# Two-layer model: four-branch mixers, dense feed-forward, then top-two expert mixture

A Trainium2 kernel in Tile, and a series of changes to it. Each change is traced through the code, then its result is given.

The kernel runs 256 tokens of width 1024 through a mixer and a dense feed-forward block, then through a second mixer and a mixture of eight experts. Weights stream through a ring of 8 KiB SBUF chunks loaded from the sync queue; TensorE multiplies into PSUM, ScalarE and VectorE evacuate and split results into high and low parts, and GpSimd does some elementwise sums. `residual_tokens` routes the tokens and leaves counts in `cnt` and slot positions in `posm`; `moe` gathers tokens by one-hot matmuls with `disp`, runs seven passes of 512 hidden columns per expert, and scatters into `acc`. Each expert's count selects one of five code versions through `tc.If`, and every version consumes the same weight blocks. Dependencies between tracked tiles become semaphores, and a tile's space is released only after all its accessors.

## The inputs

The reference program's inputs, by name, type and shape:

~~~text
x: float32 [1, 256, 1024]
positions: int32 [1, 256]
w_in: float32 [2, 1024, 8608]
b_gate: float32 [2, 4096]
sc_conv: float32 [2, 3, 512]
cf_conv: float32 [2, 31, 512]
cf_conv_bias: float32 [2, 512]
cf_ln_g: float32 [2, 512]
cf_ln_b: float32 [2, 512]
mla_q_norm: float32 [2, 256]
mla_w_uq: float32 [2, 256, 768]
mla_kv_norm: float32 [2, 128]
mla_w_ukv: float32 [2, 128, 1024]
w_branch: float32 [2, 4, 512, 1024]
w_out: float32 [2, 1024, 1024]
ln_mix_g: float32 [2, 1024]
ln_mix_b: float32 [2, 1024]
ln_ffn_g: float32 [2, 1024]
ln_ffn_b: float32 [2, 1024]
ffn_w_gate: float32 [1, 1024, 3584]
ffn_w_up: float32 [1, 1024, 3584]
ffn_w_down: float32 [1, 3584, 1024]
router_w: float32 [1, 1024, 8]
exp_w_gate: float32 [1, 8, 1024, 3584]
exp_w_up: float32 [1, 8, 1024, 3584]
exp_w_down: float32 [1, 8, 3584, 1024]
~~~

## The kernel

This version passes the check below. Parts that the changes do not touch are left out, as marked.

~~~python
import math
from collections import deque
import numpy as np
import concourse.bass as bass
import concourse.tile as tile
from concourse import mybir
F32 = mybir.dt.float32
F32R = mybir.dt.float32r
BF16 = mybir.dt.bfloat16
I32 = mybir.dt.int32
AF = mybir.ActivationFunctionType
OP = mybir.AluOpType
AX = mybir.AxisListType
ET = mybir.EngineType
PSUM = bass.MemoryType.PSUM
D = 1024
S = 256
KD = D // 128
DEPTH = 2
HEADS = 8
CHUNK = 64
NOPE, ROPE = 64, 32
DFF = 3584
FT = DFF // 128
FC = DFF // 512
NE = 8
ALPHA = float((2 * DEPTH) ** 0.25)
LN_EPS, RMS_EPS = 1e-5, 1e-6
CB = 16
SC0, CF0, CQ0, CKV0, KR0, SB0, GT0 = 0, 1536, 2560, 2816, 2944, 2976, 4512
SCT, CFT = 3, 31
BR_ORDER = (0, 2, 1, 3)
AHEAD = 1
V_GATE, V_SC, V_CF, V_CFB, V_CFG, V_CFBB = 0, 32, 44, 168, 172, 176
V_QN, V_KN, V_LMG, V_LMB, V_LFG, V_LFB, NV = 180, 182, 183, 191, 199, 207, 215
K_FREQ, K_SIGN, K_LNE, K_RMSE, K_HPI, K_LNE4, K_LNEA, NK = 0, 1, 2, 3, 4, 5, 6, 8
def _mixer_plan(l):
    w = ("w_in", l)
    p = []
    def unit(name, cols, src=w, k=KD):
        p.append((name, "S", src, k, np.asarray(cols)))
    def run(a):
        return np.arange(a, a + 128)
    p.append(("head", "K", [w] * 3, KD, [run(CQ0), run(CQ0 + 128), run(CKV0)]))
    kr = np.arange(KR0, KR0 + 32)
    unit("kr", np.tile(kr, 4))
    unit("krs", np.tile(np.roll(kr, 16), 4))
# ... lines 48 to 100 left out
def _blocks(item):
    _, mode, _, k, cols = item
    return 32 if mode == "R" else k * len(cols) if mode == "K" else k * len(cols) // 128
PLAN = _plan()
NBLK = sum(_blocks(i) for i in PLAN)
NCH = NBLK // CB
NDENSE = sum(_blocks(i) for i in PLAN if i[0] not in ("egu", "ed"))
# ... lines 108 to 121 left out
    def source(src):
        m = a[src[0]]
        for j in src[1:]:
            m = m[j]
        return m
    def take(src, cols):
        m = source(src)
        if np.array_equal(cols, np.arange(cols[0], cols[0] + len(cols))):
            return m[:, cols[0]:cols[0] + len(cols)]
        return np.concatenate([m[:, j:j + 1] for j in cols], axis=1)
# ... lines 132 to 140 left out
def _cols(v, n):
    return v.reshape(n, 128).T
# ... lines 143 to 160 left out
def _constants():
    k = np.zeros((128, NK), np.float32)
    f = 1.0 / (np.float32(10000.0) ** (np.arange(16, dtype=np.float32) * np.float32(2.0 / ROPE)))
    k[:, K_FREQ] = np.tile(f.astype(np.float32), 8)
    k[:, K_SIGN] = np.tile(np.repeat(np.float32([-1.0, 1.0]), 16), 4)
# ... lines 166 to 171 left out
RAW_BUFS, HL_BUFS, MORE_BUFS = 5, 4, 9
PB, RAMP = 4, 0
class Stream:
# ... lines 175 to 181 left out
    def mark(self):
        return self.loaded, self.split, self.pos, self.item
    def back(self, m):
        self.loaded, self.split, self.pos, self.item = m
    def load(self, n=CB):
        if self.loaded < NBLK:
            c, o = divmod(self.loaded, CB)
            s = slice(o * 128, (o + n) * 128)
            self.nc.sync.dma_start(self.raw[(c + 1) % RAW_BUFS][:, s], self.w[c][:, s])
            self.loaded += n
# ... lines 192 to 202 left out
    def widen(self, more):
        c = self.pos // CB
        self.first, self.limit = c, NBLK
        self.ring = [self.raw[(c + 1 + i) % RAW_BUFS] for i in range(RAW_BUFS)] + more
        self.refill()
    def plain(self, n):
        c, o = divmod(self.pos, CB)
        assert o + n <= CB
        self.pos += n
        return self.ring[(c - self.first) % len(self.ring)][:, o * 128:(o + n) * 128]
    def refill(self):
        while self.loaded < min(NBLK, (self.pos // CB + len(self.ring)) * CB):
            c = self.loaded // CB
            self.nc.sync.dma_start(self.ring[(c - self.first) % len(self.ring)], self.w[c])
            self.loaded += CB
    def begin(self, name):
        assert PLAN[self.item][0] == name, (PLAN[self.item], name)
        self.item += 1
# ... lines 221 to 228 left out
def trunk(tc, xt_d, pos_d, w_d, vec_d, rw_d, rows_d, cst_d, out):
    nc = tc.nc
    V, A, P, G = nc.vector, nc.scalar, nc.tensor, nc.gpsimd
    with tc.tile_pool(name="const", bufs=1) as cp, \
            tc.tile_pool(name="xp", bufs=1) as xp, \
            tc.tile_pool(name="ring", bufs=1) as ring, \
            tc.manual_schedule():
        raws = [ring.tile([128, CB * 128], F32, name=f"raw{i}") for i in range(RAW_BUFS)]
        parts = tc.tile_pool(name="parts", bufs=1)
        hl = parts.__enter__()
        whis = [hl.tile([128, CB * 128], F32R, name=f"whi{i}") for i in range(HL_BUFS)]
        wlos = [hl.tile([128, CB * 128], F32R, name=f"wlo{i}") for i in range(HL_BUFS)]
# ... lines 241 to 247 left out
        kc = cp.tile([128, NK], F32, name="kc")
        nc.sync.dma_start(kc, cst_d)
        vec = cp.tile([128, DEPTH, NV], F32, name="vec")
        nc.sync.dma_start(vec, vec_d.rearrange("l p v -> p l v"))
        cos = cp.tile([128, S], F32, name="cos")
        sin = cp.tile([128, S], F32, name="sin")
        posi = cos.bitcast(I32)
        nc.sync.dma_start(posi, bass.AP(tensor=pos_d.tensor, offset=pos_d.offset, ap=[[0, 128], [1, S]]))
        rw = cp.tile([128, KD, NE], F32, name="rw")
        nc.sync.dma_start(rw, rw_d)
        while st.loaded < (RAW_BUFS - 1) * CB:
            st.load()
        def split_to(h, lo, src):
            A.activation(h, src, AF.Copy)
            V.tensor_tensor(lo, src, h.bitcast(F32), OP.subtract)
        xs = [xp.tile([128, KD, S], F32R, name=n) for n in ("xh", "xl")]
# ... lines 264 to 268 left out
        ones = cp.tile([128, 128], F32, name="ones")
        V.memset(ones, 1.0)
        jp = cp.tile([128, 128], I32, name="jp")
        G.iota(jp, pattern=[[1, 128]], base=0, channel_multiplier=-1)
        ident = cp.tile([128, 128], F32, name="ident")
        V.tensor_scalar(ident, jp, 0.0, None, op0=OP.is_equal)
        low = cp.tile([128, 128], F32, name="low")
        V.tensor_scalar(low, jp, 0.0, None, op0=OP.is_lt)
        upp = cp.tile([128, 128], F32, name="upp")
        V.tensor_scalar(upp, jp, 0.0, None, op0=OP.is_gt)
        identb = cp.tile([128, 128], BF16, name="identb")
        V.tensor_copy(identb, ident)
        strictb = cp.tile([128, 128], BF16, name="strictb")
        V.tensor_scalar(strictb, jp, 0.0, -1e30, op0=OP.is_le, op1=OP.mult)
        chunkb = cp.tile([128, CHUNK], BF16, name="chunkb")
        V.memset(chunkb[:CHUNK], -1e30)
        V.memset(chunkb[CHUNK:], 0.0)
        small = {n: cp.tile([128] + d, t, name=n) for n, d, t in (
            ("rgb", [2, KD, NE], F32), ("rsum", [2, NE], F32), ("gbs", [2, NE], F32), ("sts", [2, 2, 6], F32),
            ("mv", [2, 2], F32), ("rs", [2], F32), ("nmr", [2], F32), ("lg", [2, NE], F32), ("rev", [NE], F32),
            ("mx", [2, 2], F32), ("oh", [2, 2, NE], F32), ("tmp8", [2, NE], F32), ("rr", [2], F32),
            ("sel", [2, NE], F32), ("cnt", [NE], I32), ("disp0", [2, 2, 128], F32R),
            ("posm", [2, NE], F32), ("wt", [2, 2], F32), ("comb", [2, NE], F32))}
        iota = cp.tile([128, 128], F32, name="iota")
        G.iota(jp, pattern=[[1, 128]], base=0, channel_multiplier=0)
        V.tensor_copy(iota, jp)
        V.tensor_scalar(small["rev"], iota[:, :NE], -1.0, float(NE), op0=OP.mult, op1=OP.add)
        hgate = cp.tile([128, DEPTH, 32], F32, name="hgate")
        V.tensor_scalar(hgate, vec[:, :, V_GATE:V_GATE + 32], 0.5, None, op0=OP.mult)
        def rope_tables():
            r, n = sin, cos
            V.tensor_copy(r, posi)
            V.tensor_scalar(r, r, kc[:, K_FREQ:K_FREQ + 1], None, op0=OP.mult)
            magic = 12582912.0
            V.tensor_scalar(n, r, float(np.float32(1.0 / (2 * math.pi))), magic, op0=OP.mult, op1=OP.add)
# ... lines 304 to 324 left out
        def split_half(h, lo, src):
            A.activation(h, src, AF.Copy, scale=0.5)
            V.scalar_tensor_tensor(lo, src, 0.5, h.bitcast(F32), op0=OP.mult, op1=OP.subtract)
        def new_hl():
            return [[t[:, j] for j in range(KD)] for t in
                    (xp.tile([128, KD, S], F32R, name="xh"), xp.tile([128, KD, S], F32R, name="xl"))]
        def rejoin(j, c, h, lo):
            G.tensor_tensor(c[:, j], h[j].bitcast(F32), lo[j].bitcast(F32), OP.add)
# ... lines 333 to 347 left out
        def finish(g):
            for lane in lanes:
                while g in lane:
                    step(lane)
        def unit(name, rh, rl, k, pool, late=None):
            tick(k)
            st.begin(name)
            ps = pool.tile([128, S], F32, name="A")
# ... lines 356 to 363 left out
        def first_units(n, rh, rl, pool):
            st.begin("head")
            ps = [pool.tile([128, S], F32, name="A") for _ in range(n)]
# ... lines 367 to 373 left out
        def rstds_of(sums, eps, pool, name):
            ts = [pool.tile([128, S], F32, name=name) for _ in sums]
# ... lines 376 to 380 left out
        def residual_units(name, rh, rl, k, X, pa, pt, bp, tp, l, g0, b0, al, eps):
            la = bp.tile([128, 3, S], F32, name="at0")
            lb = bp.tile([128, 3, S], F32, name="at1")
            s1, s2, mu = (la[:, i] for i in range(3))
            m2, rs = lb[:, 0], lb[:, 1]
            C = [X[:, j] for j in range(KD)]
            def center(j):
                V.tensor_tensor(C[j], C[j], mu, OP.subtract)
            def square(j):
                q = sq[j] = tp.tile([128, S], F32, name="tmp")
                A.activation(q, C[j], AF.Square)
# ... lines 392 to 398 left out
            def tail_sums(j):
                P.matmul(t1, ones, C[j], start=False, stop=j == KD - 1)
                P.matmul(t2, ones, sq[j], start=False, stop=j == KD - 1)
            def early_sums():
                P.matmul(t1, ones, s1, start=True, stop=False)
                P.matmul(t2, ones, s2, start=True, stop=False)
                tail_sums(5)
                tail_sums(6)
            sq = {}
            for j in range(KD):
# ... lines 409 to 412 left out
                elif j == 7:
                    t1, t2 = (pt.tile([128, S], F32, name="T") for _ in range(2))
# ... lines 415 to 421 left out
                elif j == 2:
                    part = pt.tile([128, S], F32, name="T")
# ... lines 424 to 443 left out
            def shift(j):
                V.tensor_tensor(C[j], C[j], mu, OP.subtract)
# ... lines 446 to 451 left out
            def mult(j):
                V.tensor_tensor(C[j], C[j], rs, OP.mult)
                A.activation(nh[j], C[j], AF.Identity, scale=vec[:, l, g0 + j:g0 + j + 1],
                             bias=vec[:, l, b0 + j:b0 + j + 1])
            mult(0)
            for j in range(KD):
                if j + 1 < KD:
                    mult(j + 1)
                if j < 3:
                    shift(j + 5)
                V.tensor_scalar(C[j], C[j], vec[:, l, g0 + j:g0 + j + 1], vec[:, l, b0 + j:b0 + j + 1],
                                op0=OP.mult, op1=OP.add)
                V.tensor_tensor(nl[j], C[j], nh[j].bitcast(F32), OP.subtract)
            return nh, nl
        def one_hot(dst, posm, iota, p):
            for t in range(2):
                V.tensor_tensor(dst[:, t], iota[:, None, :].to_broadcast([128, 2, 128]),
                                posm[:, t, 2 * p:2 * p + 2, None].to_broadcast([128, 2, 128]), OP.is_equal)
        def residual_tokens(name, rh, rl, k, X, mp, pa, pb, pt, al):
            R = {n: small[n] for n in small}
            lg, mx, oh, sel, tmp, rr = (R[n] for n in ("lg", "mx", "oh", "sel", "tmp8", "rr"))
            mv, rs, nmr, wt = R["mv"], R["rs"], R["nmr"], R["wt"]
            C = [X[:, j] for j in range(KD)]
            for i, c in enumerate((V_LMG, V_LMB)):
                G.tensor_tensor(R["rgb"][:, i], rw, vec[:, 1, c:c + KD, None].to_broadcast([128, KD, NE]), OP.mult)
            V.memset(lg, 0.0)
            def toks(j):
# ... lines 479 to 484 left out
            for j in range(KD):
                ps = unit(name, rh, rl, k, pa)
                if j == 0:
                    h = pb.tile([128, 2, 512], F32, name="B")
                    raw = [[h[:, 0], h[:, 1]], [pt.tile([128, 512], F32, name="T") for _ in range(2)]]
                    lp = pt.tile([128, 2, NE], F32, name="T")
# ... lines 491 to 498 left out
                elif j == 3:
                    sp = pa.tile([128, 2, NE], F32, name="A")
# ... lines 501 to 513 left out
            A.activation(rs, mv[:, :, 1], AF.Sqrt, bias=kc[:, K_LNE4:K_LNE4 + 1])
            def wide(a):
                return a[:, :, None].to_broadcast([128, 2, NE])
            def both(a):
                return a[:, None, :].to_broadcast([128, 2, NE])
# ... lines 519 to 522 left out
            nx = mp.tile([128, 2, D], F32, name="merged")
            nh = xp.tile([128, 2, D], F32R, name="xh")
            nl = xp.tile([128, 2, D], F32R, name="xl")
            parts = [(b, t, slice(b * 512, b * 512 + 512)) for b in range(2) for t in range(2)]
            def norm(b, t, s):
                A.activation(nx[:, t, s], raw[b][t], AF.Identity, scale=rs[:, t:t + 1], bias=nmr[:, t:t + 1])
                A.activation(nh[:, t, s], nx[:, t, s], AF.Copy)
            def low_part(b, t, s):
                V.tensor_tensor(nl[:, t, s], nx[:, t, s], nh[:, t, s].bitcast(F32), OP.subtract)
            norm(*parts[0])
# ... lines 533 to 536 left out
            for i in range(2):
# ... lines 538 to 542 left out
                if i == 0:
                    V.scalar_tensor_tensor(lg, oh[:, 0], -1e30, lg, op0=OP.mult, op1=OP.add)
            V.tensor_tensor(sel, oh[:, 0], oh[:, 1], OP.add)
            pp = pa.tile([128, 3, NE], F32, name="A")
            P.matmul(pp[:, 0], upp, sel[:, 0], start=True, stop=True)
            P.matmul(pp[:, 1], upp, sel[:, 1], start=True, stop=False)
            P.matmul(pp[:, 1], ones, sel[:, 0], start=False, stop=True)
            P.matmul(pp[:, 2], ones, sel[:, 0], start=True, stop=False)
            P.matmul(pp[:, 2], ones, sel[:, 1], start=False, stop=True)
            low_part(*parts[0])
            low_part(*parts[1])
            V.tensor_scalar(R["posm"], sel, -1000.0, 1000.0, op0=OP.mult, op1=OP.add)
            V.tensor_tensor(R["posm"], R["posm"], pp[:, :2], OP.add)
            one_hot(small["disp0"], small["posm"], iota, 0)
            V.tensor_copy(R["cnt"], pp[:, 2])
            norm(*parts[2])
            norm(*parts[3])
            low_part(*parts[2])
            low_part(*parts[3])
            return nh, nl, wide
        def mixer(l, xh, xl, hl):
            def v1(c):
                return vec[:, l, c:c + 1]
            with tc.tile_pool(name=f"mp{l}", bufs=1) as mp, tc.tile_pool(name=f"mt{l}", bufs=2) as mt, \
                    tc.tile_pool(name=f"pa{l}", bufs=3, space=PSUM) as pa, \
                    tc.tile_pool(name=f"pb{l}", bufs=1, space=PSUM) as pb, \
                    tc.tile_pool(name=f"pt{l}", bufs=3, space=PSUM) as pt:
                def plain(name, k=KD, rh=xh, rl=xl):
                    return unit(name, rh, rl, k, pa)
                def rms(groups, hs, ls):
                    yield
                    sums = []
                    for srcs, sqs, g0, n in groups:
                        sm = pt.tile([128, S], F32, name="T")
# ... lines 577 to 592 left out
                def branch_tiles(n):
                    br[n] = (mp.tile([128, 4, S], F32R, name=f"bh{n % 3}"),
                             mp.tile([128, 4, S], F32R, name=f"bl{n % 3}"))
                    return br[n]
                ch, cl = branch_tiles(2)
                early = mp.tile([128, 6, S], F32, name="merged")
# ... lines 599 to 603 left out
                lanes[0] += [rq]
                def rope(dst, a, b):
                    G.tensor_tensor(a, a, cos, OP.mult)
                    G.tensor_tensor(b, b, sin, OP.mult)
                    G.tensor_tensor(dst, a, b, OP.add)
                def pair(names, k, dst, rh, rl):
                    src = []
                    for nm, tg in zip(names, ("ra", "rb")):
                        t = mt.tile([128, S], F32, name=tg)
# ... lines 613 to 616 left out
                kr = mp.tile([128, S], F32, name="kr")
                krp = pair(("kr", "krs"), KD, kr, xh, xl)
                def rope_key():
                    rope(*krp)
                    yield
                rkey = rope_key()
                lanes[0].append(rkey)
                def moving(name, dst, rh, rl, k):
                    tick(4 * k)
                    st.begin(name)
                    ps = [pa.tile([128, 512], F32, name="A") for _ in range(2)]
# ... lines 628 to 644 left out
                def stick():
                    h_, l_ = branch_tiles(3)
                    sbq, sbk, sbv = sb
                    Z, L, N = {}, {}, {}
                    def scores(u):
                        z = Z[u] = pb.tile([128, 2, 512], F32, name="B")
# ... lines 651 to 660 left out
                    def soft(u):
                        ll = L[u] = mp.tile([128, 2, 384], F32, name="at0")
                        A.activation(ll, Z[u][:, :, :384], AF.Abs)
                        A.activation(ll, ll, AF.Exp, scale=-1.0)
                        A.activation(ll, ll, AF.Ln, bias=1.0)
                    def logs(u):
                        nls = N[u] = mp.tile([128, 2, 384], F32, name="at1")
# ... lines 668 to 673 left out
                    def sums(u):
                        nls, ll = N[u], L[u]
                        for i in range(2):
                            sm = pt.tile([128, 384], F32, name="T")
# ... lines 678 to 681 left out
                    def probs(u):
                        A.activation(N[u], L[u], AF.Exp)
                    def values(u):
                        attend(sbv, N[u], u)
                    def store(u):
                        split_to(h_[:, u], l_[:, u], O[u])
                    yield from pipeline((scores, soft, logs, sums, probs, values, store),
                                        (0, 2, 3, 5, 6, 8, 9), 6, 4)
                O = {}
                def attend(v, pT, u):
                    o = O[u] = pt.tile([128, S], F32, name="T")
# ... lines 693 to 699 left out
                qn = mp.tile([128, 4, S], F32, name="qa")
                qr = mp.tile([128, 2, S], F32, name="qr")
                kn = mp.tile([128, 4, S], F32, name="ka")
                vm = mp.tile([128, 2, 512], F32, name="va")
                scale = (NOPE + ROPE) ** -0.5
                def latent():
# ... lines 706 to 710 left out
                    Z, M, E, T = {}, {}, {}, {}
                    def scores(u):
                        s = Z[u] = pb.tile([128, 2, 512], F32, name="B")
# ... lines 714 to 730 left out
                    def top(u):
                        m = M[u] = mt.tile([128, 4, 4], F32, name="m")
                        for b, (c0, c1) in enumerate(blocks):
                            V.tensor_reduce(m[:, 0, 2 * b:2 * b + 2], Z[u][:, :, c0:c1], AX.X, OP.max)
                        V.tensor_scalar(m[:, 1], m[:, 0], -scale, None, op0=OP.mult)
                    def exps(u):
                        e = E[u] = mp.tile([128, 2, 384], F32, name="at0")
# ... lines 738 to 743 left out
                    def recip(u):
                        V.reciprocal(M[u][:, 3], M[u][:, 2])
                    def norm(u):
                        e = E[u]
                        for b, (c0, c1) in enumerate(blocks):
                            for i in range(2):
                                j = 2 * b + i
                                A.activation(e[:, i, c0:c1], e[:, i, c0:c1], AF.Copy, scale=M[u][:, 3, j:j + 1])
                    def turn(u):
                        pT = T[u] = mp.tile([128, 2, 384], F32, name="at1")
                        for i in range(2):
                            t = pt.tile([128, 384], F32, name="T")
                            for b in range(3):
                                P.transpose(t[:, b * 128:b * 128 + 128], E[u][:, i, b * 128:b * 128 + 128], ident)
                            A.activation(pT[:, i], t, AF.Copy)
                    def values(u):
                        attend(vm, T[u], u)
                    def store(u):
                        split_to(h_[:, u], l_[:, u], O[u])
                    yield from pipeline((scores, top, exps, recip, norm, turn, values, store),
                                        (0, 1, 2, 3, 4, 6, 7, 8), 5, 4)
                PADC = CFT - 1
                conv = mp.tile([128, 8 * S + 4 * PADC], F32, name="cc")
# ... lines 767 to 769 left out
                def conf():
# ... lines 771 to 779 left out
                    sm = pt.tile([128, S], F32, name="T")
# ... lines 781 to 785 left out
                    vr = pt.tile([128, S], F32, name="T")
                    for j in range(4):
                        sq = mt.tile([128, S], F32, name="tmp")
# ... lines 789 to 793 left out
                    for j in range(4):
                        V.tensor_tensor(ca[:, j], ca[:, j], rs, OP.mult)
                        A.activation(ca[:, j], ca[:, j], AF.Identity, scale=v1(V_CFG + j), bias=v1(V_CFBB + j))
                        e = mt.tile([128, S], F32, name="tmp")
# ... lines 798 to 801 left out
                for j in range(4):
                    a = plain("cfv")
                    e = mt.tile([128, S], F32, name="sg", bufs=AHEAD + 1)
# ... lines 805 to 822 left out
                for j in range(4):
                    c = plain("scc")
                    ct = mt.tile([128, S], F32, name="sg", bufs=AHEAD + 1)
                    A.activation(ct, c, AF.Copy)
                    u = mt.tile([128, SCT - 1 + S], F32, name="rs")
# ... lines 828 to 830 left out
                    y = mt.tile([128, S], F32, name="tmp")
# ... lines 832 to 836 left out
                merged = mp.tile([128, KD, S], F32, name="merged")
                owners = {1: cg, 2: lg}
                mh = ml = None
                for pos, n in enumerate(BR_ORDER):
                    def gate(d, e):
                        ps = plain("gate")
                        A.activation(e, ps, AF.Tanh, scale=0.5,
                                     bias=hgate[:, l, n * 8 + d:n * 8 + d + 1])
                    if pos == 3:
                        mhl = [[mp.tile([128, 4, S], F32R, name=f"b{c}{i}") for i in (1, 2)] for c in "hl"]
                        mh, ml = ([t[:, i] for t in ts for i in range(4)] for ts in mhl)
                        X = mp.tile([128, 8 * S + 4 * PADC], F32, name="cc")
                        X = X[:, :KD * S].rearrange("p (j s) -> p j s", j=KD)
                    es = {}
                    for d in range(-AHEAD, 8):
                        if d + AHEAD < 8:
                            e = es[d + AHEAD] = mt.tile([128, S], F32, name="sg", bufs=AHEAD + 1)
# ... lines 854 to 869 left out
                    if pos == 0:
                        finish(lg)
                        sb = (mp.tile([128, 4, S], F32, name="qa"), mp.tile([128, 4, S], F32, name="ka"),
                              mp.tile([128, 2, 512], F32, name="va"))
# ... lines 874 to 883 left out
        def dense_ffn(l, xh, xl):
            with tc.tile_pool(name="fp", bufs=1) as fp, tc.tile_pool(name="ft", bufs=2) as ft, \
                    tc.tile_pool(name="fpa", bufs=6, space=PSUM) as pa, \
                    tc.tile_pool(name="fpt", bufs=2, space=PSUM) as pt:
                hh = fp.tile([128, FT, S], F32R, name="hh")
                hl_ = fp.tile([128, FT, S], F32R, name="hl")
                hhs, hls = ([t[:, i] for i in range(FT)] for t in (hh, hl_))
                X = fp.tile([128, KD, S], F32, name="X")
                for j in range(KD):
                    rejoin(j, X, xh, xl)
                head = first_units(4, xh, xl, pa)
                for j in range(FT):
                    g = head[2 * j] if j < 2 else unit("fg", xh, xl, KD, pa)
                    s = ft.tile([128, S], F32, name="s")
                    A.activation(s, g, AF.Silu)
                    u = head[2 * j + 1] if j < 2 else unit("fu", xh, xl, KD, pa)
                    V.tensor_tensor(s, s, u, OP.mult)
                    split_to(hh[:, j], hl_[:, j], s)
                return residual_units("fd", hhs, hls, FT, X, pa, pt, fp, ft, l, V_LFG, V_LFB, ALPHA, K_LNE)
        xh, xl = mixer(0, xh, xl, True)
        xh, xl = dense_ffn(0, xh, xl)
        tokens = mixer(1, xh, xl, False)
        parts.__exit__(None, None, None)
        moe(tc, st, xp, tokens, small, iota, one_hot, ident, split_to, rows_d, vec, kc, out)
def moe(tc, st, xp, tokens, small, iota, one_hot, ident, split_to, rows_d, vec, kc, out):
    nc = tc.nc
    V, A, P, G = nc.vector, nc.scalar, nc.tensor, nc.gpsimd
    xth, xtl, wide = tokens
    cnt, posm, comb, oh, mx, wt, tmp = (small[n] for n in ("cnt", "posm", "comb", "oh", "mx", "wt", "tmp8"))
    with tc.tile_pool(name="more", bufs=1) as more, tc.tile_pool(name="ep", bufs=1) as ep, \
            tc.tile_pool(name="eb", bufs=1, space=PSUM) as eb:
        st.widen([more.tile([128, CB * 128], F32, name=f"more{i}") for i in range(MORE_BUFS)])
        ENGINES = [ET.PE, ET.Activation, ET.DVE, ET.SP]
        bank = [eb.tile([128, 512], F32, name=f"b{i}") for i in range(8)]
        acc = ep.tile([128, 2, D], F32, name="acc")
        rows = ep.tile([128, 2, D], F32, name="rows")
        ys = [ep.tile([128, 2, 512], F32R, name=nm) for nm in ("yh", "yl")]
        ys2 = [ep.tile([128, 2, 512], F32R, name=nm) for nm in ("y2h", "y2l")]
        h, h2, u1, u2, u3 = (ep.tile([128, 512], F32, name=nm) for nm in ("h", "h2", "u1", "u2", "u3"))
        hs = [ep.tile([128, 4, 256], F32, name=f"hs{i}") for i in range(2)]
        xs = [ep.tile([128, KD, 128], F32, name=f"xs{i}") for i in range(3)]
        xs2 = ep.tile([128, KD, 128], F32, name="xsb")
        disp = [small["disp0"], ep.tile([128, 2, 2, 128], F32R, name="disp1")]
        dt = [ep.tile([128, 2, 128], F32R, name=f"dt{i}") for i in range(2)]
        key = ep.tile([128, 128], F32, name="key")
        d2 = ep.tile([128, 2, 128], F32R, name="d2")
        dt2 = ep.tile([128, 2, 128], F32R, name="dt2")
        def load_rows(i):
            A.dma_start(rows, bass.AP(tensor=rows_d.tensor, offset=rows_d.offset + i * D,
                                      ap=[[0, 128], [D, 2], [1, D]]))
        def start_acc():
            for t in range(2):
                G.tensor_tensor(acc[:, t], xth[:, t].bitcast(F32), xtl[:, t].bitcast(F32), OP.add)
                G.tensor_tensor(acc[:, t], acc[:, t], rows[:, 0], OP.mult)
                G.tensor_tensor(acc[:, t], acc[:, t], rows[:, 1], OP.add)
        def weights():
            V.tensor_tensor(wt[:, 1], mx[:, 1], mx[:, 0], OP.subtract)
            A.activation(wt[:, 1], wt[:, 1], AF.Exp)
            V.tensor_scalar(wt[:, 0], wt[:, 1], 1.0, None, op0=OP.add)
            V.reciprocal(wt[:, 0], wt[:, 0])
            V.tensor_scalar(wt[:, 0], wt[:, 0], 1.0 / ALPHA, None, op0=OP.mult)
            V.tensor_tensor(wt[:, 1], wt[:, 1], wt[:, 0], OP.mult)
            V.tensor_tensor(comb, oh[:, 0], wide(wt[:, 0]), OP.mult)
            V.tensor_tensor(tmp, oh[:, 1], wide(wt[:, 1]), OP.mult)
            V.tensor_tensor(comb, comb, tmp, OP.add)
        def features(ps, k, dst, act=False):
            g, b = (vec[:, 1, c + k:c + k + 1] for c in (V_LMG, V_LMB))
            if act:
                A.activation(dst, ps, AF.Identity, scale=g, bias=b)
            else:
                V.tensor_scalar(dst, ps, g, b, op0=OP.mult, op1=OP.add)
        def gather(p, banks):
            for q in range(4):
                ps = banks[q % len(banks)].rearrange("p (d j c) -> p d j c", d=2, j=2)
                for d in range(2):
                    k = 2 * q + d
                    for i, src in enumerate((xth, xtl)):
                        for t in range(2):
                            P.matmul(ps[:, d], src[:, t, k * 128:k * 128 + 128], disp[p % 2][:, t],
                                     start=i == t == 0, stop=i == t == 1)
                yield
                for j in range(2):
                    for d in range(2):
                        features(ps[:, d, j], 2 * q + d, xs[(2 * p + j) % 3][:, 2 * q + d], p > 0 or j > 0)
                yield
        def turn_dispatch(dst, src, ps):
            ps = ps[:, :256].rearrange("p (t c) -> p t c", t=2)
            for t in range(2):
                P.transpose(ps[:, t], src(t).bitcast(F32), ident)
            A.activation(dst, ps, AF.Copy)
        def add(t, e, ps, ns=(0, 1)):
            for p, n in zip(ps, ns):
                s = slice(n * 512, n * 512 + 512)
                V.scalar_tensor_tensor(acc[:, t, s], p, comb[:, t, e:e + 1], acc[:, t, s],
                                       op0=OP.mult, op1=OP.add)
        def scatter(e, t, banks, ns=(0, 1), d=None, y=None):
            d, y = d or dt[e % 2], y or ys
            for p, n in zip(banks, ns):
                P.matmul(p, d[:, t], y[0][:, n], start=True, stop=False)
                P.matmul(p, d[:, t], y[1][:, n], start=False, stop=True)
            add(t, e, banks, ns)
        def foresee(e):
            if e < NE:
                tc.mark_branch_hint_location(f"usual{e}", "LikelyTaken", ENGINES)
        def expert(e, fold, second):
            x = xs[e % 3]
            big, quad = second == 128, second == 32
            width = 64 + (32 if quad else 0) if fold else 128
            tb, y = bank[2], bank[3:5]
            y2 = bank[6:8] if big else bank[5:7]
            aux = bank[:1] if big else bank[2:3] if quad else bank[5:7]
            half = [slice(0, 64), slice(64, 128)]
            fin = e == NE - 1
            def quarter(c):
                return slice(32 * c, 32 * c + 32)
            def two(ps, s, w, first, last):
                for c in half:
                    P.matmul(ps[c], s[:, c], w, start=first, stop=last)
            def gather2():
                if fold:
                    V.tensor_copy(d2.rearrange("p t (c j) -> p t c j", c=4),
                                  disp[e // 2 % 2][:, :, e % 2, None, 64:96].bitcast(F32)
                                  .to_broadcast([128, 2, 4, 32]))
                    return x[:, :, 64:96]
                if quad:
                    V.tensor_scalar(key.rearrange("p (c j) -> p c j", c=4),
                                    iota[:, None, :32].to_broadcast([128, 4, 32]), 128.0, None, op0=OP.add)
                else:
                    V.tensor_scalar(key, iota, 128.0, None, op0=OP.add)
                V.tensor_tensor(d2, key[:, None, :].to_broadcast([128, 2, 128]),
                                posm[:, :, e:e + 1].to_broadcast([128, 2, 128]), OP.is_equal)
                return xs2[:, :, :second]
            def fetch():
                ps = [bank[6 + k // 4][:, k % 4 * 128:k % 4 * 128 + second] for k in range(KD)]
                for k in range(KD):
                    for i, src in enumerate((xth, xtl)):
                        for t in range(2):
                            P.matmul(ps[k], src[:, t, k * 128:k * 128 + 128], d2[:, t, :second],
                                     start=i == t == 0, stop=i == t == 1)
                for k in range(KD):
                    features(ps[k], k, xs2[:, k, :second], quad)
            def up(i, hooks):
                st.begin("egu")
                w = []
                for k in range(KD):
                    first, last = k == 0, k == KD - 1
                    w.append([st.plain(4) for _ in range(2)])
                    if fold:
                        for c, m in zip(half, w[k]):
                            P.matmul(bank[0][c], x[:, k, :64], m, start=first, stop=last)
                    else:
                        for b, m in zip(bank, w[k]):
                            two(b, x[:, k], m, first, last)
                    if big:
                        for b, m in zip((bank[2], bank[5]), w[k]):
                            two(b, x2[:, k], m, first, last)
                    if not quad:
                        st.refill()
                    for f in hooks.get(k, ()):
                        f()
                if quad:
                    for k in range(KD):
                        for c, m in enumerate(w[k]):
                            q = quarter(2 * (k % 2) + c)
                            P.matmul(bank[7][q], x2[:, k], m, start=k < 2, stop=k >= KD - 2)
                    st.refill()
            def act(i):
                if fold:
                    A.activation(h[:64], bank[0][:64], AF.Silu)
                    A.activation(u1[:64], bank[0][64:], AF.Copy)
                else:
                    A.activation(h, bank[0], AF.Silu)
                if quad:
                    q = slice(64, 96) if fold else slice(0, 32)
                    d, v = (h, u1) if fold else (h2, u2)
                    near, far = (64, 0) if fold else (0, 64)
                    A.activation(d[q], bank[7][far:far + 32], AF.Copy)
                    V.tensor_tensor(d[q], d[q], bank[7][near:near + 32], OP.add)
                    A.activation(v[q], bank[7][32:64], AF.Copy)
                    A.activation(u3[q], bank[7][96:], AF.Copy)
                    V.tensor_tensor(v[q], v[q], u3[q], OP.add)
                    A.activation(d[q], d[q], AF.Silu)
                elif big:
                    A.activation(h2, bank[2], AF.Silu)
            def mul(i):
                if fold:
                    V.tensor_tensor(h[:width], h[:width], u1[:width], OP.mult)
                else:
                    V.tensor_tensor(h, h, bank[1], OP.mult)
                    if quad:
                        V.tensor_tensor(h2[:32], h2[:32], u2[:32], OP.mult)
                    elif big:
                        V.tensor_tensor(h2, h2, bank[5], OP.mult)
            def turn_block(src, n, ps, dst):
                for b in range(4):
                    P.transpose(ps[:, b * n:b * n + n], src[:n, b * 128:b * 128 + 128], ident[:n, :n])
                A.activation(dst, ps[:, :4 * n].rearrange("p (f c) -> p f c", f=4), AF.Copy)
            def turn(i):
                turn_block(h, width, bank[0] if big else tb, hs[i % 2][:, :, :width])
                if not fold and second:
                    turn_block(h2, second, bank[2] if big else bank[7], hs[i % 2][:, :, 128:128 + second])
            def down(i, hooks):
                st.begin("ed")
                a = hs[i % 2]
                first, last = i == 0, i == FC - 1
                late = fin and last
                w = []
                def main(f, n):
                    if fold:
                        P.matmul(y[n][half[(f + n) % 2]], a[:, f, :64], w[f][n], start=first and f < 2,
                                 stop=last and f > 1)
                    else:
                        two(y[n], a[:, f, :128], w[f][n], first and f == 0, last and f == 3)
                    if big:
                        two(y2[n], a[:, f, 128:], w[f][n], first and f == 0, last and f == 3)
                def quarters():
                    c = 64 if fold else 128
                    for n in range(2):
                        for f in range(4):
                            P.matmul(y2[n][quarter(f)], a[:, f, c:c + 32], w[f][n], start=first, stop=last)
                if quad and last:
                    w += [[st.plain(4) for _ in range(2)] for _ in range(4)]
                    quarters()
                    if not late:
                        for n in range(2):
                            split_to(ys2[0][:, n], ys2[1][:, n], y2[n])
                for f in range(4):
                    if len(w) == f:
                        w.append([st.plain(4) for _ in range(2)])
                    if not late:
                        for n in range(2):
                            main(f, n)
                        if not quad:
                            st.refill()
                    for k in hooks.get(f, ()):
                        k()
                if late:
                    for n in range(2):
                        for f in range(4):
                            main(f, n)
                        evac(n)
                if quad and not last:
                    quarters()
                st.refill()
            def evac(n):
                split_to(ys[0][:, n], ys[1][:, n], y[n])
            x2 = gather2() if second else None
            if big:
                fetch()
            ds = disp[e // 2 % 2][:, :, e % 2]
            bg = None
            for i in range(FC):
                if i == FC - 1:
                    foresee(e + 1)
                hooks = {}
                if i and not big:
                    hooks[6 if i == 1 and quad else 3] = [lambda: turn(i - 1)]
                if i == 0 and quad and not fold:
                    hooks[2] = [fetch]
                if i == 3 and fold:
                    V.tensor_copy(ds[:, :, 64:], ds[:, :, :64].bitcast(F32))
                turns = {4: (dt[e % 2], lambda t: ds[:, t]), 2: (dt2, lambda t: d2[:, t])}
                turns = [turns[i]] if i == 4 or i == 2 and second else []
                if turns and not big:
                    hooks[5] = [lambda: turn_dispatch(*turns[0], aux[0])]
                if e and i == 1:
                    for t in range(2):
                        hooks.setdefault(1 + 4 * t, []).append(
                            lambda t=t: scatter(e - 1, t, bank[6:8] if big else bank[5:7]))
                up(i, hooks)
                act(i)
                if (e, i) == (0, 1):
                    weights()
                mul(i)
                if big:
                    turn(i)
                if i:
                    last = i == FC - 1 and not big
                    down(i - 1, {2: [lambda: turn(i)]} if last and not quad else {})
                    if last and quad:
                        turn(i)
                if turns and big:
                    turn_dispatch(*turns[0], aux[0])
                if e % 2 == 1 and e + 1 < NE:
                    if i == 1:
                        one_hot(disp[(e // 2 + 1) % 2], posm, iota, e // 2 + 1)
                        bg = gather(e // 2 + 1, aux)
                    if bg is not None and 2 <= i < 6:
                        next(bg, None)
                        next(bg, None)
            down(FC - 1, {})
            if fin:
                for t in range(2):
                    scatter(e, t, (bank[2 * t],), (0,))
# ... lines 1178 to 1180 left out
            if second:
                if big or fin:
                    for n in range(2):
                        split_to(ys2[0][:, n], ys2[1][:, n], y2[n])
                for t, bs in enumerate((y2, (bank[2], bank[5] if big else bank[7]))):
                    scatter(e, t, bs, d=dt2, y=ys2)
        foresee(0)
        for _ in gather(0, bank[4:8]):
# ... lines 1189 to 1191 left out
        for e in range(NE):
            mark, ends = st.mark(), set()
            def version(*a):
                st.back(mark)
                expert(e, *a)
                ends.add(st.mark())
            n = nc.values_load(cnt[0:1, e:e + 1], engines=ENGINES, min_val=0, max_val=S)
            with tc.If((n - 65) * (n - 96) > 0, label=f"usual{e}") as other:
                with tc.If(n < 65) as few:
                    version(True, 0)
                with few.Else():
                    with tc.If(n > 128) as many:
                        with tc.If(n < 161) as most:
                            version(False, 32)
                        with most.Else():
                            version(False, 128)
                    with many.Else():
                        version(False, 0)
            with other.Else():
                version(True, 32)
            assert len(ends) == 1
            if e == 0:
                load_rows(2)
        rs = ep.tile([128, 2], F32, name="rsd")
        A.activation(rs, kc[:, K_LNE:K_LNE + 2], AF.Sqrt)
        for t, b in enumerate((1, 5)):
            scatter(NE - 1, t, (bank[b],), (1,))
        mv = ep.tile([128, 2, 2], F32, name="mv")
        sts = ep.tile([128, 2, 2, 6], F32, name="bn")
# ... lines 1221 to 1227 left out
        nmr = ep.tile([128, 2], F32, name="nmr")
# ... lines 1229 to 1240 left out
def kernel(**inputs):
# ... lines 1242 to 1254 left out
    args = [nc.dram_tensor(n, v.shape, mybir.dt.from_np(v.dtype), kind="ExternalInput").ap()
            for n, v in arrays.items()]
    o = nc.dram_tensor("out_0_dram", (S, D), F32, kind="ExternalOutput").ap()
# ... lines 1258 to 1262 left out
~~~

## The check

Each version is built for the chip and then run in the instruction-level simulator with its race detector on. The run must end, and the outputs must be finite and agree with the reference within bounds. A version can fail by a data race (a PSUM bank conflict among them), a semaphore race, a deadlock, NaN or inf, wrong values, a read of memory that it has not written, or a refusal by the build. The simulator fills memory that was never written with NaN and refuses most reads of bytes that still belong to an earlier tile. Tile gives a tile its slot at its first write; tiles of one tag take their slots in the order in which the code first writes them, while other ready work may be reordered; a deadlock over slots is found when the kernel is built.

## Change 1, to the kernel above

This one passes the check and is taken as given; some later changes start from it.

~~~diff
--- before.py
+++ after.py
@@ -287,7 +287,7 @@
             ("rgb", [2, KD, NE], F32), ("rsum", [2, NE], F32), ("gbs", [2, NE], F32), ("sts", [2, 2, 6], F32),
             ("mv", [2, 2], F32), ("rs", [2], F32), ("nmr", [2], F32), ("lg", [2, NE], F32), ("rev", [NE], F32),
             ("mx", [2, 2], F32), ("oh", [2, 2, NE], F32), ("tmp8", [2, NE], F32), ("rr", [2], F32),
-            ("sel", [2, NE], F32), ("cnt", [NE], I32), ("disp0", [2, 2, 128], F32R),
+            ("sel", [2, NE], F32), ("cnt", [NE], I32), ("big", [NE], F32), ("mid", [NE], F32),
             ("posm", [2, NE], F32), ("wt", [2, 2], F32), ("comb", [2, NE], F32))}
         iota = cp.tile([128, 128], F32, name="iota")
         G.iota(jp, pattern=[[1, 128]], base=0, channel_multiplier=0)
@@ -463,10 +463,6 @@
                                 op0=OP.mult, op1=OP.add)
                 V.tensor_tensor(nl[j], C[j], nh[j].bitcast(F32), OP.subtract)
             return nh, nl
-        def one_hot(dst, posm, iota, p):
-            for t in range(2):
-                V.tensor_tensor(dst[:, t], iota[:, None, :].to_broadcast([128, 2, 128]),
-                                posm[:, t, 2 * p:2 * p + 2, None].to_broadcast([128, 2, 128]), OP.is_equal)
         def residual_tokens(name, rh, rl, k, X, mp, pa, pb, pt, al):
             R = {n: small[n] for n in small}
             lg, mx, oh, sel, tmp, rr = (R[n] for n in ("lg", "mx", "oh", "sel", "tmp8", "rr"))
@@ -553,8 +549,9 @@
             low_part(*parts[1])
             V.tensor_scalar(R["posm"], sel, -1000.0, 1000.0, op0=OP.mult, op1=OP.add)
             V.tensor_tensor(R["posm"], R["posm"], pp[:, :2], OP.add)
-            one_hot(small["disp0"], small["posm"], iota, 0)
             V.tensor_copy(R["cnt"], pp[:, 2])
+            V.tensor_scalar(R["big"], pp[:, 2], 192.5, None, op0=OP.is_gt)
+            V.tensor_scalar(R["mid"], R["big"], -1.0, 1.0, op0=OP.mult, op1=OP.add)
             norm(*parts[2])
             norm(*parts[3])
             low_part(*parts[2])
@@ -904,8 +901,8 @@
         xh, xl = dense_ffn(0, xh, xl)
         tokens = mixer(1, xh, xl, False)
         parts.__exit__(None, None, None)
-        moe(tc, st, xp, tokens, small, iota, one_hot, ident, split_to, rows_d, vec, kc, out)
-def moe(tc, st, xp, tokens, small, iota, one_hot, ident, split_to, rows_d, vec, kc, out):
+        moe(tc, st, xp, tokens, small, iota, ident, split_to, rows_d, vec, kc, out)
+def moe(tc, st, xp, tokens, small, iota, ident, split_to, rows_d, vec, kc, out):
     nc = tc.nc
     V, A, P, G = nc.vector, nc.scalar, nc.tensor, nc.gpsimd
     xth, xtl, wide = tokens
@@ -923,11 +920,12 @@
         hs = [ep.tile([128, 4, 256], F32, name=f"hs{i}") for i in range(2)]
         xs = [ep.tile([128, KD, 128], F32, name=f"xs{i}") for i in range(3)]
         xs2 = ep.tile([128, KD, 128], F32, name="xsb")
-        disp = [small["disp0"], ep.tile([128, 2, 2, 128], F32R, name="disp1")]
+        disp = [ep.tile([128, 2, 2, 128], F32R, name=f"disp{i}") for i in range(2)]
         dt = [ep.tile([128, 2, 128], F32R, name=f"dt{i}") for i in range(2)]
         key = ep.tile([128, 128], F32, name="key")
         d2 = ep.tile([128, 2, 128], F32R, name="d2")
         dt2 = ep.tile([128, 2, 128], F32R, name="dt2")
+        counts = [nc.values_load(cnt[0:1, e:e + 1], engines=ENGINES, min_val=0, max_val=S) for e in range(NE)]
         def load_rows(i):
             A.dma_start(rows, bass.AP(tensor=rows_d.tensor, offset=rows_d.offset + i * D,
                                       ap=[[0, 128], [D, 2], [1, D]]))
@@ -946,6 +944,10 @@
             V.tensor_tensor(comb, oh[:, 0], wide(wt[:, 0]), OP.mult)
             V.tensor_tensor(tmp, oh[:, 1], wide(wt[:, 1]), OP.mult)
             V.tensor_tensor(comb, comb, tmp, OP.add)
+        def one_hot(p):
+            for t in range(2):
+                V.tensor_tensor(disp[p % 2][:, t], iota[:, None, :].to_broadcast([128, 2, 128]),
+                                posm[:, t, 2 * p:2 * p + 2, None].to_broadcast([128, 2, 128]), OP.is_equal)
         def features(ps, k, dst, act=False):
             g, b = (vec[:, 1, c + k:c + k + 1] for c in (V_LMG, V_LMB))
             if act:
@@ -1166,7 +1168,7 @@
                     turn_dispatch(*turns[0], aux[0])
                 if e % 2 == 1 and e + 1 < NE:
                     if i == 1:
-                        one_hot(disp[(e // 2 + 1) % 2], posm, iota, e // 2 + 1)
+                        one_hot(e // 2 + 1)
                         bg = gather(e // 2 + 1, aux)
                     if bg is not None and 2 <= i < 6:
                         next(bg, None)
@@ -1184,6 +1186,7 @@
                         split_to(ys2[0][:, n], ys2[1][:, n], y2[n])
                 for t, bs in enumerate((y2, (bank[2], bank[5] if big else bank[7]))):
                     scatter(e, t, bs, d=dt2, y=ys2)
+        one_hot(0)
         foresee(0)
         for _ in gather(0, bank[4:8]):
             pass
@@ -1195,7 +1198,7 @@
                 st.back(mark)
                 expert(e, *a)
                 ends.add(st.mark())
-            n = nc.values_load(cnt[0:1, e:e + 1], engines=ENGINES, min_val=0, max_val=S)
+            n = counts[e]
             with tc.If((n - 65) * (n - 96) > 0, label=f"usual{e}") as other:
                 with tc.If(n < 65) as few:
                     version(True, 0)
~~~

## Change 2, on top of change 1

~~~diff
--- before.py
+++ after.py
@@ -287,7 +287,7 @@
             ("rgb", [2, KD, NE], F32), ("rsum", [2, NE], F32), ("gbs", [2, NE], F32), ("sts", [2, 2, 6], F32),
             ("mv", [2, 2], F32), ("rs", [2], F32), ("nmr", [2], F32), ("lg", [2, NE], F32), ("rev", [NE], F32),
             ("mx", [2, 2], F32), ("oh", [2, 2, NE], F32), ("tmp8", [2, NE], F32), ("rr", [2], F32),
-            ("sel", [2, NE], F32), ("cnt", [NE], I32), ("big", [NE], F32), ("mid", [NE], F32),
+            ("sel", [2, NE], F32), ("cnt", [NE], I32),
             ("posm", [2, NE], F32), ("wt", [2, 2], F32), ("comb", [2, NE], F32))}
         iota = cp.tile([128, 128], F32, name="iota")
         G.iota(jp, pattern=[[1, 128]], base=0, channel_multiplier=0)
@@ -550,13 +550,12 @@
             V.tensor_scalar(R["posm"], sel, -1000.0, 1000.0, op0=OP.mult, op1=OP.add)
             V.tensor_tensor(R["posm"], R["posm"], pp[:, :2], OP.add)
             V.tensor_copy(R["cnt"], pp[:, 2])
-            V.tensor_scalar(R["big"], pp[:, 2], 192.5, None, op0=OP.is_gt)
-            V.tensor_scalar(R["mid"], R["big"], -1.0, 1.0, op0=OP.mult, op1=OP.add)
             norm(*parts[2])
             norm(*parts[3])
-            low_part(*parts[2])
-            low_part(*parts[3])
-            return nh, nl, wide
+            def rest():
+                low_part(*parts[2])
+                low_part(*parts[3])
+            return nh, nl, wide, rest
         def mixer(l, xh, xl, hl):
             def v1(c):
                 return vec[:, l, c:c + 1]
@@ -905,7 +904,7 @@
 def moe(tc, st, xp, tokens, small, iota, ident, split_to, rows_d, vec, kc, out):
     nc = tc.nc
     V, A, P, G = nc.vector, nc.scalar, nc.tensor, nc.gpsimd
-    xth, xtl, wide = tokens
+    xth, xtl, wide, rest = tokens
     cnt, posm, comb, oh, mx, wt, tmp = (small[n] for n in ("cnt", "posm", "comb", "oh", "mx", "wt", "tmp8"))
     with tc.tile_pool(name="more", bufs=1) as more, tc.tile_pool(name="ep", bufs=1) as ep, \
             tc.tile_pool(name="eb", bufs=1, space=PSUM) as eb:
@@ -925,7 +924,6 @@
         key = ep.tile([128, 128], F32, name="key")
         d2 = ep.tile([128, 2, 128], F32R, name="d2")
         dt2 = ep.tile([128, 2, 128], F32R, name="dt2")
-        counts = [nc.values_load(cnt[0:1, e:e + 1], engines=ENGINES, min_val=0, max_val=S) for e in range(NE)]
         def load_rows(i):
             A.dma_start(rows, bass.AP(tensor=rows_d.tensor, offset=rows_d.offset + i * D,
                                       ap=[[0, 128], [D, 2], [1, D]]))
@@ -1187,6 +1185,7 @@
                 for t, bs in enumerate((y2, (bank[2], bank[5] if big else bank[7]))):
                     scatter(e, t, bs, d=dt2, y=ys2)
         one_hot(0)
+        rest()
         foresee(0)
         for _ in gather(0, bank[4:8]):
             pass
@@ -1198,7 +1197,7 @@
                 st.back(mark)
                 expert(e, *a)
                 ends.add(st.mark())
-            n = counts[e]
+            n = nc.values_load(cnt[0:1, e:e + 1], engines=ENGINES, min_val=0, max_val=S)
             with tc.If((n - 65) * (n - 96) > 0, label=f"usual{e}") as other:
                 with tc.If(n < 65) as few:
                     version(True, 0)
~~~

The change drops `big`, `mid` and `counts`, loads counts in the loop, and defers the last two `low_part` calls to a `rest` closure that `moe` runs after `one_hot(0)`. Two things are to be checked: whether the bytes of `nx` still belong to it when `rest()` reads them, and whether `nl` is complete before `gather` and `start_acc` read it as `xtl`.

`nx` is `mp.tile([128, 2, D], F32, name="merged")`, 8 KiB per partition in the one slot that its tag has in the pool `mp1`. `rest()` runs `low_part(*parts[2])` and `low_part(*parts[3])`, which read columns 512 to 1023 of `nx`. By then the `with` in `mixer` has closed `mp1`, and `moe` has opened `more` and `ep`. `more` takes nine tiles of 8 KiB, 72 KiB, where `parts` returned 64 KiB, so the new pools reach into the mixer's space.

A tile is released after all its accessors, so `mp1` is not vacated before both deferred calls have run. Ahead of them on VectorE, under `tc.manual_schedule()`, stands `one_hot(0)`, the first write of `disp[0]` in `ep`. It waits for the space of `mp1`; `mp1` waits for `nx`, one slot held and none released; `nx` waits for two `low_part` calls; they wait behind `one_hot(0)`.

For `nl`, `rest()` is written ahead of `gather`, so columns 512 to 1023 would come in time, but the circle stops the build first.

Verdict: it deadlocks.

Result: the version deadlocked.

~~~text
DeadlockException: Deadlock detected!
  line 1260, in kernel: with tile.TileContext(nc) as tc:
~~~

## Change 3, to the kernel above

~~~diff
--- before.py
+++ after.py
@@ -1096,20 +1096,8 @@
                         two(y[n], a[:, f, :128], w[f][n], first and f == 0, last and f == 3)
                     if big:
                         two(y2[n], a[:, f, 128:], w[f][n], first and f == 0, last and f == 3)
-                def quarters():
-                    c = 64 if fold else 128
-                    for n in range(2):
-                        for f in range(4):
-                            P.matmul(y2[n][quarter(f)], a[:, f, c:c + 32], w[f][n], start=first, stop=last)
-                if quad and last:
-                    w += [[st.plain(4) for _ in range(2)] for _ in range(4)]
-                    quarters()
-                    if not late:
-                        for n in range(2):
-                            split_to(ys2[0][:, n], ys2[1][:, n], y2[n])
                 for f in range(4):
-                    if len(w) == f:
-                        w.append([st.plain(4) for _ in range(2)])
+                    w.append([st.plain(4) for _ in range(2)])
                     if not late:
                         for n in range(2):
                             main(f, n)
@@ -1122,8 +1110,11 @@
                         for f in range(4):
                             main(f, n)
                         evac(n)
-                if quad and not last:
-                    quarters()
+                if quad:
+                    c = 64 if fold else 128
+                    for n in range(2):
+                        for f in range(4):
+                            P.matmul(y2[n][quarter(f)], a[:, f, c:c + 32], w[f][n], start=first, stop=last)
                 st.refill()
             def evac(n):
                 split_to(ys[0][:, n], ys[1][:, n], y[n])
~~~

The change removes the `quarters` helper from `down` and issues the quarter matmuls after the main loop in every pass, the last included. Two things are to be checked: whether the ring slices in `w` still hold their weights when the quarter matmuls read them, and whether `ys2` holds the split of `y2` before `scatter(e, t, bs, d=dt2, y=ys2)` in every version with `second`.

In a `quad` version `down` takes 4 x 2 slices of four blocks, two chunks of `CB`, and `if not quad:` skips the refill inside the loop. The one refill stands after the quarter matmuls, and it reuses only slots of chunks that `self.pos // CB` has passed. Its DMAs are traced after the reads and ordered behind them, so `w` still holds its weights.

`ys2` is the pair `y2h` and `y2l`. The removed block split `y2` when `quad and last` held and `late` did not. The split that stays stands under `if big or fin:`. For an expert below 7 in `version(True, 32)` or `version(False, 32)`, both flags are false, so `y2` is accumulated and never copied out.

`scatter(e, t, bs, d=dt2, y=ys2)` follows, and its first matmul takes `y[0][:, n]`, which is `y2h`. Two choices for 256 tokens give 512 rows, 64 per expert on average, and 65 to 96 rows select `version(True, 32)`. The first such expert with no `big` one before it reads a tile without a write, in space that `ep` took over from earlier pools.

Verdict: it reads memory that it has not written, or goes out of bounds.

Result: the version read memory that it had not written, or went out of bounds.

~~~text
RuntimeError: Attempt to read data for sbuf tensor y2h_10375 (id: 348) accessed memory that's potentially conflicting with
  - cc_9585 (line 848, 
~~~

## Change 4, on top of change 1

~~~diff
--- before.py
+++ after.py
@@ -986,7 +986,7 @@
             add(t, e, banks, ns)
         def foresee(e):
             if e < NE:
-                tc.mark_branch_hint_location(f"usual{e}", "LikelyTaken", ENGINES)
+                tc.mark_branch_hint_location(f"expert{e}", "LikelyTaken", ENGINES)
         def expert(e, fold, second):
             x = xs[e % 3]
             big, quad = second == 128, second == 32
@@ -1014,8 +1014,6 @@
                     V.tensor_scalar(key, iota, 128.0, None, op0=OP.add)
                 V.tensor_tensor(d2, key[:, None, :].to_broadcast([128, 2, 128]),
                                 posm[:, :, e:e + 1].to_broadcast([128, 2, 128]), OP.is_equal)
-                return xs2[:, :, :second]
-            def fetch():
                 ps = [bank[6 + k // 4][:, k % 4 * 128:k % 4 * 128 + second] for k in range(KD)]
                 for k in range(KD):
                     for i, src in enumerate((xth, xtl)):
@@ -1023,7 +1021,8 @@
                             P.matmul(ps[k], src[:, t, k * 128:k * 128 + 128], d2[:, t, :second],
                                      start=i == t == 0, stop=i == t == 1)
                 for k in range(KD):
-                    features(ps[k], k, xs2[:, k, :second], quad)
+                    features(ps[k], k, xs2[:, k, :second])
+                return xs2[:, :, :second]
             def up(i, hooks):
                 st.begin("egu")
                 w = []
@@ -1098,20 +1097,8 @@
                         two(y[n], a[:, f, :128], w[f][n], first and f == 0, last and f == 3)
                     if big:
                         two(y2[n], a[:, f, 128:], w[f][n], first and f == 0, last and f == 3)
-                def quarters():
-                    c = 64 if fold else 128
-                    for n in range(2):
-                        for f in range(4):
-                            P.matmul(y2[n][quarter(f)], a[:, f, c:c + 32], w[f][n], start=first, stop=last)
-                if quad and last:
-                    w += [[st.plain(4) for _ in range(2)] for _ in range(4)]
-                    quarters()
-                    if not late:
-                        for n in range(2):
-                            split_to(ys2[0][:, n], ys2[1][:, n], y2[n])
                 for f in range(4):
-                    if len(w) == f:
-                        w.append([st.plain(4) for _ in range(2)])
+                    w.append([st.plain(4) for _ in range(2)])
                     if not late:
                         for n in range(2):
                             main(f, n)
@@ -1124,48 +1111,42 @@
                         for f in range(4):
                             main(f, n)
                         evac(n)
-                if quad and not last:
-                    quarters()
+                if quad:
+                    c = 64 if fold else 128
+                    for n in range(2):
+                        for f in range(4):
+                            P.matmul(y2[n][quarter(f)], a[:, f, c:c + 32], w[f][n], start=first, stop=last)
                 st.refill()
             def evac(n):
                 split_to(ys[0][:, n], ys[1][:, n], y[n])
             x2 = gather2() if second else None
-            if big:
-                fetch()
-            ds = disp[e // 2 % 2][:, :, e % 2]
             bg = None
             for i in range(FC):
                 if i == FC - 1:
                     foresee(e + 1)
                 hooks = {}
                 if i and not big:
-                    hooks[6 if i == 1 and quad else 3] = [lambda: turn(i - 1)]
-                if i == 0 and quad and not fold:
-                    hooks[2] = [fetch]
-                if i == 3 and fold:
-                    V.tensor_copy(ds[:, :, 64:], ds[:, :, :64].bitcast(F32))
-                turns = {4: (dt[e % 2], lambda t: ds[:, t]), 2: (dt2, lambda t: d2[:, t])}
-                turns = [turns[i]] if i == 4 or i == 2 and second else []
-                if turns and not big:
-                    hooks[5] = [lambda: turn_dispatch(*turns[0], aux[0])]
+                    hooks[3] = [lambda: turn(i - 1)]
                 if e and i == 1:
                     for t in range(2):
                         hooks.setdefault(1 + 4 * t, []).append(
                             lambda t=t: scatter(e - 1, t, bank[6:8] if big else bank[5:7]))
                 up(i, hooks)
                 act(i)
+                if i == 3:
+                    ds = disp[e // 2 % 2][:, :, e % 2]
+                    if fold:
+                        V.tensor_copy(ds[:, :, 64:], ds[:, :, :64].bitcast(F32))
+                    turn_dispatch(dt[e % 2], lambda t: ds[:, t], aux[0])
                 if (e, i) == (0, 1):
                     weights()
                 mul(i)
                 if big:
                     turn(i)
+                if second and i == 0:
+                    turn_dispatch(dt2, lambda t: d2[:, t], aux[0])
                 if i:
-                    last = i == FC - 1 and not big
-                    down(i - 1, {2: [lambda: turn(i)]} if last and not quad else {})
-                    if last and quad:
-                        turn(i)
-                if turns and big:
-                    turn_dispatch(*turns[0], aux[0])
+                    down(i - 1, {2: [lambda: turn(i)]} if i == FC - 1 and not big else {})
                 if e % 2 == 1 and e + 1 < NE:
                     if i == 1:
                         one_hot(e // 2 + 1)
@@ -1181,9 +1162,8 @@
                 for n in range(2):
                     evac(n)
             if second:
-                if big or fin:
-                    for n in range(2):
-                        split_to(ys2[0][:, n], ys2[1][:, n], y2[n])
+                for n in range(2):
+                    split_to(ys2[0][:, n], ys2[1][:, n], y2[n])
                 for t, bs in enumerate((y2, (bank[2], bank[5] if big else bank[7]))):
                     scatter(e, t, bs, d=dt2, y=ys2)
         one_hot(0)
@@ -1199,9 +1179,9 @@
                 expert(e, *a)
                 ends.add(st.mark())
             n = counts[e]
-            with tc.If((n - 65) * (n - 96) > 0, label=f"usual{e}") as other:
-                with tc.If(n < 65) as few:
-                    version(True, 0)
+            with tc.If(n > 64, label=f"expert{e}") as some:
+                with tc.If(n < 97) as few:
+                    version(True, 32)
                 with few.Else():
                     with tc.If(n > 128) as many:
                         with tc.If(n < 161) as most:
@@ -1210,8 +1190,8 @@
                             version(False, 128)
                     with many.Else():
                         version(False, 0)
-            with other.Else():
-                version(True, 32)
+            with some.Else():
+                version(True, 0)
             assert len(ends) == 1
             if e == 0:
                 load_rows(2)
~~~

The change reorders the branches under an `expert{e}` label, folds `fetch` into `gather2`, issues the quarter matmuls last in `down`, and moves the `turn_dispatch` calls out of the hooks. Two things are to be checked: whether `aux[0]` holds no live data at each `turn_dispatch`, and whether `dt2` and `ys2` are complete before the `scatter` that uses them in every version with `second`.

`turn_dispatch` transposes into `aux[0]` and copies the result out at once. For `quad` that is `bank[2]`, also `tb`; `turn_block` empties it into `hs` on each use, and `up` works in banks 0, 1 and 7. For `big` it is `bank[0]`: at `i == 0`, `act` and `turn(0)` have read it, and at `i == 3`, `act` has moved it to `h`, while `mul` reads banks 1 and 5. Otherwise it is `bank[5]`: `add` drains the scatter of `e - 1` during `up(1)`, and two `next` calls per pass finish each gather's matmuls and `features` together. No call meets live data.

`gather2` fills all of `d2` in each form, `dt2` is copied from it at `i == 0`, and the scatter follows pass 6. `down(FC - 1, {})` completes `y2`, for `quad` in four quarters of 32 partitions. `split_to` now stands directly under `if second:`, so both halves of both `ys2` tiles are written before `scatter` reads them.

The branches keep their ranges, with bounds 64, 96, 128 and 160.

Verdict: it passes the check.

Result: the version passed the check.

## Change 5, on top of change 4

~~~diff
--- before.py
+++ after.py
@@ -919,7 +919,7 @@
         h, h2, u1, u2, u3 = (ep.tile([128, 512], F32, name=nm) for nm in ("h", "h2", "u1", "u2", "u3"))
         hs = [ep.tile([128, 4, 256], F32, name=f"hs{i}") for i in range(2)]
         xs = [ep.tile([128, KD, 128], F32, name=f"xs{i}") for i in range(3)]
-        xs2 = ep.tile([128, KD, 128], F32, name="xsb")
+        xs2 = ep.tile([128, KD, 128], F32, name="xs2")
         disp = [ep.tile([128, 2, 2, 128], F32R, name=f"disp{i}") for i in range(2)]
         dt = [ep.tile([128, 2, 128], F32R, name=f"dt{i}") for i in range(2)]
         key = ep.tile([128, 128], F32, name="key")
~~~

The change renames the tile behind `xs2` in the `ep` pool from `xsb` to `xs2`. Two things are to be checked: whether the tile keeps a slot of its own beside the tiles named `f"xs{i}"` in a pool with `bufs=1`, and whether `gather2` fills `xs2[:, :, :second]` before `up` reads it as `x2`.

A tile's tag is its name, and `ep` has `bufs=1`. The list `xs` already makes `xs0`, `xs1` and `xs2`, so the renamed tile and `xs[2]` are two tiles on one slot. `gather(0, bank[4:8])` fills `xs[0]` and `xs[1]`. All versions of expert 0 are in the program, and `gather2` in `version(False, 32)` makes the first write of the renamed tile, which takes the slot. `xs[2]` is first written inside expert 1: `gather` with `p` 1 and `j` 0 gives `(2 * p + j) % 3` equal to 2, through the `A.activation` in `features`.

That write needs a slot: one exists, one is held, none is free. The holder is released after its last accessor, and `gather2` and `up` use it in every expert up to 7. Those accesses lie in later `tc.If` blocks, each scheduled as a unit. The write waits for the release, the release for expert 7, and expert 7 for expert 1's block, which contains the write.

Within a version that uses the tile, `gather2` fills all eight `k` before `up` reads `x2`; that order is sound, but the circle closes over the slot.

Verdict: it deadlocks.

Result: the version deadlocked.

~~~text
DeadlockException: Deadlock detected!
Tile xs2_10387 (needed by I-13679, InstActivation from kernel.py::954) is waiting for a slot of tag 'xs2' (without tag= or offset=, a tile's tag is its name) of pool 'ep' (bufs=1); all of that tag's slots are held by xs2_10388.
If the tiles on a line above must be live at the same time, raise bufs= for their tag or give some of them another tag.
  line 1241, in kernel: with tile.TileContext(nc) as tc:
~~~
